# A change to a kernel

A Trainium2 kernel in Tile. Each change is traced through the code before it is run; then its result is given, and at the end why.

## The inputs

From the reference program:

~~~python
D_MODEL = 1024
BATCH = 1
SEQ = 512
DEPTH = 1
HEAD_DIM = 64
MEM_LEN = 256
GRID_W = 64
NA_HEADS = D_MODEL // (2 * HEAD_DIM)
NA_WIN_ROWS = 8
NA_WIN_COLS = 16
DIL_PAIRS = ((128, 1), (512, 4), (2048, 16))
DIL_GROUPS = len(DIL_PAIRS)
DIL_HEADS_PER_GROUP = D_MODEL // (4 * HEAD_DIM)
DIL_HEADS = DIL_GROUPS * DIL_HEADS_PER_GROUP
DIL_BLOCK = 128
MEM_HEADS = 4
T5_BUCKETS = 32
T5_MAX_DIST = 1024
N_GROUPS = 4
EXPERTS_PER_GROUP = 8
N_EXPERTS = N_GROUPS * EXPERTS_PER_GROUP
TOP_K = 2
D_EXPERT = D_MODEL // 2
MOE_BLOCK = 256
EPS = 1e-6
NEG_INF = -1e30
NA_W = NA_HEADS * HEAD_DIM
DIL_W = DIL_HEADS * HEAD_DIM
DIL_OUT_W = DIL_HEADS_PER_GROUP * HEAD_DIM
MEM_W = MEM_HEADS * HEAD_DIM
IN_COLS = 3 * NA_W + 3 * DIL_W + MEM_W
MIX_W = NA_W + DIL_OUT_W + MEM_W
IN_SPLITS = (NA_W, 2 * NA_W, 3 * NA_W, 3 * NA_W + DIL_W, 3 * NA_W + 2 * DIL_W, 3 * NA_W + 3 * DIL_W)
kernel_name = 'hybrid_natten_dilated_memory_hmoe_encoder'
_drawn_inputs = setup_inputs
def setup_inputs(seed: int = 0) -> dict:
    key = jax.random.key(seed)
    ks = jax.random.split(key, 18)
    f32 = jnp.float32
    def nrm(k, shape, sc):
        return jax.random.normal(k, shape, f32) * sc
    L = DEPTH
    return {
        'x': nrm(ks[0], (BATCH, SEQ, D_MODEL), 1.0),
        'mem': nrm(ks[1], (BATCH, MEM_LEN, D_MODEL), 1.0),
        'g_mix': 1.0 + nrm(ks[2], (L, D_MODEL), 0.02),
        'w_in': nrm(ks[3], (L, D_MODEL, IN_COLS), D_MODEL ** -0.5),
        'qk_gain': 1.0 + nrm(ks[4], (L, 3, 2, HEAD_DIM), 0.02),
        'na_rpb': nrm(ks[5], (L, NA_HEADS, 2 * NA_WIN_ROWS - 1, 2 * NA_WIN_COLS - 1), 0.1),
        't5_table': nrm(ks[6], (T5_BUCKETS, DIL_HEADS), 0.1),
        'g_mem': 1.0 + nrm(ks[7], (L, D_MODEL), 0.02),
        'w_mem_kv': nrm(ks[8], (L, D_MODEL, 2 * MEM_W), D_MODEL ** -0.5),
        'w_out': nrm(ks[9], (L, MIX_W, D_MODEL), MIX_W ** -0.5),
        'g_ffn': 1.0 + nrm(ks[10], (L, D_MODEL), 0.02),
        'w_r1': nrm(ks[11], (L, D_MODEL, N_GROUPS), D_MODEL ** -0.5),
        'b_r1': nrm(ks[12], (L, N_GROUPS), 0.01),
        'w_r2': nrm(ks[13], (L, D_MODEL, N_EXPERTS), D_MODEL ** -0.5),
        'b_r2': nrm(ks[14], (L, N_EXPERTS), 0.01),
        'w1': nrm(ks[15], (L, N_EXPERTS, D_MODEL, D_EXPERT), D_MODEL ** -0.5),
        'w3': nrm(ks[16], (L, N_EXPERTS, D_MODEL, D_EXPERT), D_MODEL ** -0.5),
        'w2': nrm(ks[17], (L, N_EXPERTS, D_EXPERT, D_MODEL), D_EXPERT ** -0.5),
    }
def setup_inputs(seed=0):
    import zlib
    import numpy as np
    out = dict(_drawn_inputs(seed))
    spreads = {}
    factors = {'g_mix': 3.76,
     'qk_gain': 4.464,
     'na_rpb': 2.933,
     't5_table': 3.163,
     'g_mem': 8.0,
     'b_r1': 23.648,
     'b_r2': 31.448,
     'g_ffn': 8.0}
    for name, (base, spread) in spreads.items():
        noise = np.random.default_rng([zlib.crc32(name.encode()), seed]).standard_normal(out[name].shape)
        drawn = base * np.exp(spread * noise) if base else spread * noise
        out[name] = jnp.asarray(drawn.astype(out[name].dtype))
    for name, factor in factors.items():
        out[name] = (out[name] * factor).astype(out[name].dtype)
    return out
~~~

## The kernel

This version passes the check below. Parts that the changes do not touch are left out, as marked.

~~~python
import math
from contextlib import ExitStack
import numpy as np
import concourse.bass as bass
import concourse.tile as tile
from concourse import mybir
from concourse.act_sets import SETS
from concourse.masks import make_identity
from concourse._compat import with_exitstack
F32 = mybir.dt.float32
F32R = mybir.dt.float32r
BF16 = mybir.dt.bfloat16
I32 = mybir.dt.int32
U32 = mybir.dt.uint32
AF = mybir.ActivationFunctionType
ALU = mybir.AluOpType
AX = mybir.AxisListType
PS = bass.MemoryType.PSUM
DR = bass.MemoryType.DRAM
P = 128
S = 512
D = 1024
KT = D // P
M = 256
NE = 32
NPAIR = 16
CAP = 64
FAR = 1024
F = 512
EPS = 1e-6
NEG = -1e30
RING = "k2 b q k1 h h g g m m h h d e j k v w".split()
AGAIN = ["k0", "va"] + RING
LN_EXP = [s.name for s in SETS].index("natural_log_exp_and_others")
NA_KEYS = ((64, 248), (0, 248), (0, 248), (0, 192))
NA_COL = (0, 184, 184, 432)
QA, KA, VA, QD, KD, VD, QM = 0, 512, 1024, 1536, 2304, 3072, 3840
@with_exitstack
def tile_encoder(ctx: ExitStack, tc, x, mem, g_mix, g_mem, g_ffk, w_in, w_kv, w_out, gains,
                 na_tab, dil_tab, w_r, b_r, w1, w3, w2, out):
    nc = tc.nc
    V = nc.vector
    cst = ctx.enter_context(tc.tile_pool(name="cst", bufs=1))
    drp = ctx.enter_context(tc.tile_pool(name="drp", bufs=1, space=DR))
    gov = drp.tile([S, NE], F32, name="gov")
    xd = drp.tile([S, D], F32, name="xd")
    man = ExitStack()
    man.enter_context(tc.manual_schedule())
    def xtile(name, n=D):
        return cst.tile([P, 4, n], F32, name=name, tag="x", padded_shape=[P, 4, D])
    rk = ctx.enter_context(tc.tile_pool(name="rk", bufs=1))
    big = ctx.enter_context(tc.tile_pool(name="big", bufs=1))
    BUFS = {"q": 1, "g": 2, "h": 4, "b": 1, "m": 2, "k0": 1, "k1": 1, "k2": 1, "va": 1}
    x_sb = xtile("x_sb")
    gx = cst.tile([P, KT], F32, name="gx")
    gm = cst.tile([P, KT], F32, name="gm")
    gfk = cst.tile([P, 2, KT], F32, name="gfk")
    gn = cst.tile([P, 6], F32, name="gn")
    nc.scalar.add_instruction(mybir.InstLoadActFuncSet(
        name=nc.get_next_instruction_name(), engine=mybir.EngineType.Activation, ins=[], outs=[],
        act_func_set_id=LN_EXP))
    nc.scalar.dma_start(gx, g_mix)
    nc.scalar.dma_start(gn, gains)
    nc.scalar.dma_start(gm, g_mem)
    ident = cst.tile([P, P], F32, name="ident")
    make_identity(nc, ident)
    keep = ExitStack()
    r1 = keep.enter_context(tc.tile_pool(name="r1", bufs=1))
    def granule(kind, name, dt=F32):
        return big.tile([P, 4, 512], dt, name=name, tag=kind, bufs=BUFS[kind])
    att_stack = ExitStack()
    r3 = att_stack.enter_context(tc.tile_pool(name="r3", bufs=1, side="right"))
    for tag, n in (("kvm", 4), ("qTm", 4), ("dtmp", 2), ("vt", 2), ("vt", 2)):
        r3.tile([P, n * 256], F32, name="place", tag=tag, bufs=2 if tag == "vt" else 1)
    r2 = att_stack.enter_context(tc.tile_pool(name="r2", bufs=1, side="right"))
    wr = r2.tile([P, KT, 36], F32, name="wr")
    br = r2.tile([P, 36], F32, name="br")
    ps_stack = ExitStack()
    ps = ps_stack.enter_context(tc.tile_pool(name="ps", bufs=1, space=PS))
    def bank(tag, bufs, name):
        return ps.tile([P, 512], F32, name=name, tag=tag, bufs=bufs)
    NPT = 3
    pts, lgs = [0], set()
    def pt(name):
        pts[0] += 1
        return bank("pt", NPT, name)
    def pt_wait(n=1):
        while pts[0] > NPT - n:
            yield
            yield
    def lg_wait(*js):
        while any(j in lgs for j in js):
            yield
            yield
        lgs.update(js)
    active, soft_q, out_q = [], [], []
    urgency = {}
    def start(q):
        if q and q[0][0]():
            g = q.pop(0)[1]
            active.append(g)
            urgency[g] = 0
    def advance(g):
        try:
            u = next(g)
            urgency[g] = 5 if u is None else u
        except StopIteration:
            active.remove(g)
    def phase():
        for g in sorted(active, key=lambda g: urgency.get(g, 5)):
            advance(g)
    def join(g):
        active.append(g)
        advance(g)
    def step(products=None, before=None):
        pts[0] = 0
        lgs.clear()
        start(out_q)
        start(out_q)
        start(soft_q)
        phase()
        if products:
            products()
        phase()
        if before:
            before()
    def rstd_ops(st):
        return [
            ("V", 0.07, lambda: V.tensor_scalar(st[:, 1], st[:, 0], 1.0 / D, EPS, op0=ALU.mult, op1=ALU.add)),
            ("A", 0.1, lambda: nc.scalar.activation(st[:, 2], st[:, 1], AF.Ln)),
            ("A", 0.1, lambda: nc.scalar.activation(st[:, 2], st[:, 2], AF.Exp, scale=-0.5)),
            ("V", 0.07, lambda: V.tensor_mul(st[:, 3], st[:, 2], st[:, 2])),
            ("V", 0.07, lambda: V.tensor_mul(st[:, 3], st[:, 3], st[:, 1])),
            ("V", 0.07, lambda: V.tensor_scalar(st[:, 3], st[:, 3], -0.5, 1.5, op0=ALU.mult, op1=ALU.add)),
            ("V", 0.07, lambda: V.tensor_mul(st[:, 3], st[:, 3], st[:, 2])),
        ]
    def rstd_end(st):
        for _, _, op in rstd_ops(st):
            op()
        return st[:, 3]
    NW, NG = 7, 18
    first_w = granule("q", "wq", F32R)
    for tag in [f"mix{a}{c}" for a in range(3) for c in "hl"] + [f"w{i}" for i in range(4, 2 * NW)] + ["mix3h", "mix3l"]:
        r1.tile([P, 512], F32R, name="place", tag=tag)
    slots = [2 * NW - (8 * NG + 16) % (2 * NW)]
    def pieces(n):
        def piece():
            i = slots[0] % (2 * NW)
            slots[0] += 1
            t = first_w[:, i] if i < 4 else r1.tile([P, 512], F32R, name="wp", tag=f"w{i}")
            return t.rearrange("p (a b) -> p a b", b=n)
        return [piece(), piece()]
    def halves(src, dst, eng=None):
        nc.scalar.activation(dst[0], src, AF.Copy)
        (eng or nc.gpsimd).tensor_sub(dst[1], src, dst[0])
        return dst
    amid, rows_ready = {}, []
    class Group:
        def __init__(self, src, col, post, order="nat", steps=4, rows=None, dims=False):
            self.src, self.col, self.post, self.order, self.steps, self.dims = src, col, post, order, steps, dims
            self.left, self.rows = steps, hT if rows is None else rows
            self.hi, self.lo = [], []
        @property
        def done(self):
            return self.left == 0
        def load(self, parts=1):
            self.raw = granule("g", "wc").rearrange("p a (b c) -> p (a b) c", c=2 * P)
            src = self.src[:, self.col:self.col + 2 * P].rearrange("(k p) c -> p k c", p=P)
            for i in range(0, KT, KT // parts):
                ks = slice(i, i + KT // parts)
                nc.sync.dma_start(self.raw[:, ks], src[:, ks])
        def split(self, q, eng=None):
            s = self.raw[:, 2 * q:2 * q + 2]
            h, l = halves(s, pieces(2 * P), eng)
            for k in range(2):
                self.hi.append(h[:, k])
                self.lo.append(l[:, k])
        def tokens(self, a):
            if self.order == "rot":
                return [slice(a * P - 64, a * P + 64)] if a else [slice(0, 64), slice(S - 64, S)]
            return [slice(a * P, (a + 1) * P)]
# ... lines 182 to 203 left out
    def by_col(t):
        return t.rearrange("p (c r) -> p r c", r=8)
    def by_row(t):
        return t.rearrange("p (r c) -> p r c", r=8)
    def by_tok(t):
        return t.rearrange("p (s j) -> p s j", j=4)
    def places(dst, src, a, order, rot):
        n = a * P
        if order == "cls":
            return [(dst.rearrange("p (j s) -> p s j", j=4)[:, 32 * a:32 * a + 32], by_tok(src))]
        if order == "col":
            d, s = by_col(dst)[:, 2 * a:2 * a + 2], src.rearrange("p (r c) -> p r c", r=2)
            return [(d[:, :, 8:64], s[:, :, 0:56]), (d[:, :, 0:8], s[:, :, 56:64])] if rot else [(d, s)]
        if not rot:
            return [(dst[:, n:n + P], src)]
        if a == 3:
            return [(dst[:, n + 64:n + P], src[:, 0:64]), (dst[:, 0:64], src[:, 64:P])]
        return [(dst[:, n + 64:n + P + 64], src)]
    def qk_post(g, a, p, gi, order, rot, fac, dst):
# ... lines 223 to 225 left out
        sq = r2.tile([P, 2 * P], F32, name="sq", tag="sq", bufs=1)
        raw = r2.tile([P, 4, 64], F32, name="raw", tag="raw", bufs=4)
        w = r2.tile([P, 3, 4], F32, name="rw", tag="rw", bufs=5)
# ... lines 229 to 255 left out
    def v_post(g, a, p, fac, dst):
        yield
        yield 1
        nc.scalar.activation(dst, p[:, 0:2 * P], AF.Copy, scale=fac(a))
        g.left -= 1
    def v_edge(g, p):
        yield
        yield 1
        nc.scalar.activation(box_v["d"][0:64, 0, 0:256], p[0:64, 0:256], AF.Copy, scale=fac[0:64, 0, 0, 0:1])
        nc.scalar.activation(box_v["e"][0:64], p[0:64, 256:512].rearrange("p (h d) -> p h d", h=2), AF.Copy,
                             scale=fac[0:64, 2, 0, 0:1])
        g.left -= 1
    def v_turn(g, b, p, order, fac, dst):
        yield
        yield 0
        vt = r3.tile([P, S], F32, name="vt", tag="vt", bufs=2)
# ... lines 272 to 288 left out
    def logits(qT, kT, q0, ks):
        lg = [bank(f"lg{j}", 1, f"lg{j}") for j in range(2)]
        for k0, n, c0 in ks:
            for j in range(2):
                nc.tensor.matmul(lg[j][:, c0:c0 + n], qT[j * 64:(j + 1) * 64, q0:q0 + P],
                                 kT[j * 64:(j + 1) * 64, k0:k0 + n], start=True, stop=True)
        return lg
    def softmax(lg, bias, lo, hi, pr, st, fill=True):
# ... lines 297 to 308 left out
    def chunks(hi):
        return [(c, min(P, hi - c)) for c in range(0, hi, P)]
    def transpose_p(pr, cs):
        q = pt("pT")
        for j in range(2):
            for n, (c, w) in enumerate(cs):
                o = (j * len(cs) + n) * P
                nc.tensor.transpose(q[:w, o:o + P], pr[:, j, c:c + w], ident)
        return q
    def evict_p(q, cs):
        m = len(cs)
        sv = r2.tile([P, 4, P], F32, name="pTs", tag="pT", bufs=2)[:, 0:2 * m].rearrange("p (j c) q -> p j c q", c=m)
        qv = q[:, 0:2 * m * P].rearrange("p (j c q) -> p j c q", j=2, c=m)
        if all(w == P for c, w in cs):
            V.tensor_copy(sv, qv)
        else:
            for n, (c, w) in enumerate(cs):
                V.tensor_copy(sv[:w, :, n], qv[:w, :, n])
        return sv
    def pv(acc, sv, v, cs):
        for n, (c, w) in enumerate(cs):
            for j in range(2):
                nc.tensor.matmul(acc[j * 64:(j + 1) * 64, :], v(n, j)[:w, :], sv[:w, j, n, :],
                                 start=(n == 0), stop=(n == len(cs) - 1), skip_group_check=True)
    turn = [0]
    accs = {}
    live = [0]
    def acc_of(g):
        if g not in accs:
            accs[g] = bank("pv", 1, "acc")
        return accs[g]
    def ptile(name):
        live[0] += 1
        return r2.tile([P, 2, 256], F32, name=name, tag="pr", bufs=NPR)
    NPR = 4
    mixh, mixl, mixb = [None] * 8, [None] * 8, {}
    done_last = []
    def mix_tiles(k):
        t = granule("m", "mixm", F32R)
        for i in range(2):
            mixh[k // 2 * 2 + i], mixl[k // 2 * 2 + i] = t[:, 2 * i], t[:, 2 * i + 1]
    def mix_store(k, src, a=None):
        if k < 4:
            if a not in mixb:
                mixb[a] = [r1.tile([P, 4, P], F32R, name="mixb", tag=f"mix{a}{c}") for c in "hl"]
            h, l = [t[:, k] for t in mixb[a]]
        else:
            if mixh[k] is None:
                mix_tiles(k)
            h, l = (mixh[k], mixl[k]) if len(src.shape) == 2 else (by_col(mixh[k]), by_col(mixl[k]))
        nc.scalar.activation(h, src, AF.Copy)
        V.tensor_sub(l, src, h)
    def unit(g, place, a, qT, kT, ks, bias, lo, hi, v, vready, after, last, then=None):
# ... lines 362 to 365 left out
        st = r2.tile([P, 2, 4], F32, name="st", tag="st", bufs=6)
# ... lines 367 to 393 left out
    def dil_unit(hp, g, i, left):
        yield from lg_wait(0, 1)
        if g == 0:
# ... lines 397 to 404 left out
            else:
                if i % 2 == 0:
                    dil["p", i // 2] = r3.tile([P, 2, 2, 256], F32, name="dp0", tag=("qTm", "kvm")[i // 2])
# ... lines 408 to 410 left out
        else:
# ... lines 412 to 418 left out
            pr = r1.tile([P, 2, 2, P], F32, name="dp1", tag=f"mix{2 * hp + i // 2}{'hl'[i % 2]}")
# ... lines 420 to 430 left out
    def dil_merge(hp, box):
        stt = dil[hp, "st"]
        yield
        cl = r2.tile([P, 4, 2, 2, 2], F32, name="cl", tag="nat", bufs=2)
        nat = r2.tile([P, 4, 2, 2, 2], F32, name="nat", tag="nat", bufs=2)
# ... lines 436 to 454 left out
        w = r2.tile([P, 6, 4, 2], F32, name="mrg", tag="mrg", bufs=2)
# ... lines 456 to 469 left out
        al = r2.tile([P, 4, 4], F32, name="al", tag="al", bufs=1)
# ... lines 471 to 486 left out
        acl = r2.tile([P, 4, 2, 2], F32, name="acl", tag="acl", bufs=2)
        V.tensor_copy(acl.rearrange("p j g h -> p (j g h)"), q[:, 0:16])
        box.append((w, acl))
    def dil_pv(hp, g, i, box, turn_of, vready):
# ... lines 491 to 516 left out
            def v(c, j):
                h = h0 + j
                return box_v["e"][:, hp, j * 64:(j + 1) * 64] if i + c == 4 else box_v["d"][:, i + c, h * 64:(h + 1) * 64]
# ... lines 520 to 527 left out
        if i == 3 and g == 1:
            tmp = r3.tile([P, 512], F32, name="dtmp", tag="dtmp", bufs=1)
# ... lines 530 to 540 left out
    def qk_tile(base, key):
        kind = (base in (QA, KA), key)
        if kind not in qk_pairs:
            qk_pairs[kind] = granule(f"k{key}", "qk")
        i = 2 * (base in (KA, KD))
        return qk_pairs[kind][:, i:i + 2]
    hTg = {c: [granule("h", f"hT{c}{j}", F32R) for j in range(2)] for c in "hl"}
    hT = {c: [g[:, k, :] for g in hTg[c] for k in range(4)] for c in "hl"}
    mT2 = {c: [r1.tile([P, 2, M], F32R, name=f"mT{c}{q}", tag=f"mix{q}{c}") for q in range(4)] for c in "hl"}
    mT = {c: [mT2[c][k // 2][:, k % 2, :] for k in range(KT)] for c in "hl"}
    fac = cst.tile([P, 5, 2, 4], F32, name="fac")
    box_v = {}
    def facs(kind):
        return [lambda a, i=i: fac[:, kind, i, a:a + 1] for i in range(2)]
    def qk(base, gi, order, rot, dd, key):
        def post(g, a, p):
            if key not in dd:
                dd[key] = qk_tile(base, key)
                if base == QA:
                    na_prefetch(0)
                    na_prefetch(1)
            return qk_post(g, a, p, gi, order, rot, facs(0), dd[key])
        return Group(w_in, base + key * 256, post)
    mm = {}
    def mem_k(g, a, p):
        if "kv" not in mm:
            mm["kv"] = r3.tile([P, 2, 2, M], F32, name="kvm", tag="kvm")
        return qk_post(g, a, p, 5, "nat", False, facs(4), mm["kv"][:, 0])
    def mem_v(g, a, p):
        return v_post(g, a, p, facs(4)[0], mm["kv"][:, 1, a])
    def mem_q(g, a, p):
        if "q" not in mm:
            mm["q"] = r3.tile([P, 2, S], F32, name="qTm", tag="qTm")
        return qk_post(g, a, p, 4, "col", False, facs(0), mm["q"])
    def dil_v(w):
        def post(g, a, p):
            if "d" not in box_v:
                t = xtile("vd")
                box_v["d"], box_v["row"], box_v["e"] = t[:, :, 0:768], t[:, :, 768:768 + P], t[:, 0:2, 768 + P:D]
            if w == 0 and a == 0:
                return v_edge(g, p)
            if w:
                return v_turn(g, a, p, "cls", fac[:, 1, 0], box_v["d"][:, :, 256 * w + a * P:256 * w + (a + 1) * P])
            return v_post(g, a, p, facs(2)[0], box_v["d"][:, a, 0:256])
        return Group(w_in, VD + 256 * w, post, "nat" if w else "rot", dims=w > 0)
    def na_v(n):
        def post(g, b, p):
            if "a" not in box_v:
                box_v["a"] = granule("va", "va")
            return v_turn(g, b, p, "col", fac[:, 3, 0], box_v["a"][:, :, (2 * n + b) * P:(2 * n + b + 1) * P])
        return Group(w_in, VA + 256 * n, post, dims=True)
# ... lines 592 to 602 left out
    def room():
        return live[0] < NPR
# ... lines 605 to 607 left out
    def dil_logits(hp, g):
        for i in range(4):
            soft_q.append((lambda: gk[2 * g].done and (g == 1 or hp == 0 or turn[0] > TM[1]), dil_unit(hp, g, i, left[hp])))
    def mem_unit(hp, a):
        yield from unit(TM[hp], a, a, mm["q"][:, hp], mm["kv"][:, 0, hp], [(0, M, 0)], None, 0, M,
                        lambda c, j: mm["kv"][:, 1, c, (2 * hp + j) * 64:(2 * hp + j + 1) * 64], lambda: vm.done,
                        lambda acc, place: mix_store(6 + hp, acc) if a == 3 else None, a == 3)
    for hp in range(2):
        dil[hp, "st"] = r2.tile([P, 4, 3, 2, 4], F32, name="dst", tag="dst", bufs=2)
# ... lines 617 to 630 left out
    def na_prefetch(n):
        if n < len(na_order) and n not in nab:
            hp, a = na_order[n]
            lo, hi = NA_KEYS[a]
            if not nab:
                box_v["b"] = rk.tile([P, 2, 2, 256], F32, name="nab", tag="G")
            nab[n] = box_v["b"][:, n % 2]
            nc.scalar.dma_start(nab[n][:, :, 0:hi - lo],
                                na_tab[2 * hp:2 * hp + 2, :, NA_COL[a]:NA_COL[a] + hi - lo].rearrange("h p c -> p h c"))
    def na_unit(n, hp, a):
        lo, hi = NA_KEYS[a]
        ks = [(384, 128, 0), (0, 64, 128)] if a == 3 else [(128 * a + lo, hi - lo, lo)]
        def after(acc, place):
            mix_store(hp, acc[:, place], a)
            if hp == 3:
                done_last.append(a)
        yield from unit(TA[hp], a if hp < 2 else a % 2 * 2 + hp - 2, a, qTa[hp // 2][:, hp % 2], kTa[hp // 2][:, hp % 2], ks,
                        lambda j: nab[n][:, j], lo, hi,
                        lambda c, j: box_v["a"][:, (a + c) % 4, (2 * hp + j) * 64:(2 * hp + j + 1) * 64], lambda: av[hp // 2].done,
                        after, a == 3 and hp != 2, lambda: na_prefetch(n + 2))
    for n, (hp, a) in enumerate(na_order):
        soft_q.append((lambda hp=hp: ak[hp // 2].done and room(), na_unit(n, hp, a)))
    st = r2.tile([P, 4, 4], F32, name="rst", tag="rst", bufs=2)
    def rows_turn(a):
        q = [bank(f"lg{j}", 1, "rT") if a % 2 else pt("rT") for j in range(2)]
        for k in range(KT):
            nc.tensor.transpose(q[k // 4][:, k % 4 * P:(k % 4 + 1) * P], x_sb[:, a, k * P:(k + 1) * P], ident)
        return q
    def rows_split(a, q, *others):
        others = list(others) + [lambda: None] * 4
        ts = []
        for j in range(2):
            t = r2.tile([P, 2, 256], F32, name="rt", tag="pr", bufs=NPR).rearrange("p a (b c) -> p (a b) c", c=P)
# ... lines 664 to 673 left out
    def rows_squares(a):
        junk = r2.tile([P, D], BF16, name="junk", tag="pT", bufs=2)
        if a >= 2:
            V.tensor_tensor_reduce(junk, x_sb[:, a], x_sb[:, a], 1.0, 0.0, ALU.mult, ALU.add, st[:, 0, a:a + 1])
        else:
            nc.scalar.activation(junk, x_sb[:, a], AF.Square, accum_out=st[:, 0, a:a + 1])
    rdr = drp.tile([S], F32, name="rdr")
    def fac_now():
        V.tensor_copy(fac[:, 0, 0], rstd_end(st))
        factor(0)
        rows_ready.append(True)
# ... lines 685 to 708 left out
    def factor(n):
        V.scalar_tensor_tensor(fac[:, n, 1], fac[:, n, 0], 1.0 / 64, fac[:, n, 0], op0=ALU.mult, op1=ALU.mult)
    mem_sb = granule("m", "mem_sb")
    ms = [[mem_sb[:, 2 * a + f] for f in range(2)] for a in range(2)]
    def mem_rows():
# ... lines 714 to 717 left out
        sm = r2.tile([P, 4, 4], F32, name="rst", tag="rst", bufs=2)
        for a in range(2):
            for f in range(2):
                junk = r2.tile([P, 512], BF16, name="junk", tag="pT", bufs=2)
# ... lines 722 to 738 left out
                V.scalar_tensor_tensor(fac[:, 4, 1, 0:2], fac[:, 4, 0, 0:2], 1.0 / 64, fac[:, 4, 0, 0:2], op0=ALU.mult, op1=ALU.mult)
    def consts_late():
        yield
        nc.scalar.dma_start(wr, w_r.rearrange("(k p) c -> p k c", p=P))
        nc.scalar.dma_start(br, bass.AP(tensor=b_r.tensor, offset=b_r.offset, ap=[[0, P], [1, 36]]))
        nc.scalar.dma_start(gfk, g_ffk)
        yield
        yield
        yield
        yield
        V.tensor_tensor(wr, wr, gfk[:, 1].unsqueeze(2).to_broadcast([P, KT, 36]), op=ALU.mult)
    def load_x(*rows, n=1):
        for a in rows:
            for c in range(0, D, D // n):
                nc.sync.dma_start(x_sb[:, a, c:c + D // n], x[a * P:(a + 1) * P, c:c + D // n])
    q = pt("warm")
    for k in range(14):
        nc.tensor.transpose(q[:, k % 4 * P:(k % 4 + 1) * P], ident, ident)
    load_x(0, n=2)
    groups[0].load(4)
    load_x(1, 2, 3)
    groups[1].load()
    for a in range(2):
        for f in range(2):
            nc.sync.dma_start(ms[a][f], mem[a * P:(a + 1) * P, f * 512:(f + 1) * 512])
    for h in range(4):
        nc.sync.dma_start(dt[:, h], dil_tab[h])
    q = rows_turn(0)
    groups[0].split(0)
    def split_rest():
        groups[0].split(2, V)
        groups[0].split(3)
    rows_split(0, q, lambda: groups[0].split(1), *([lambda: None] * 2), split_rest)
    def rows_next():
        rows_split(1, rows_turn(1))
        for g in range(3):
            V.tensor_scalar_mul(gn[:, 2 * g:2 * g + 1], gn[:, 2 * g:2 * g + 1], 0.125)
    for a in range(2):
        rows_squares(a)
    amid[0, 2] = rows_next
    active += [rows_late(), mem_rows()]
    wo_raw, wo_parts, wo_big = {}, {}, {}
    def load_wo(n, hk):
        t = granule("g", "wo")
        nc.sync.dma_start(t, w_out[hk * 512:(hk + 1) * 512, n * 512:(n + 1) * 512].rearrange("(k p) c -> p k c", p=P))
        wo_raw[n, hk] = t
    turns = [(pr, w) for pr in range(NPAIR) for w in range(3)]
    turns[-4], turns[-3] = turns[-3], turns[-4]
    order = [(pr, w, q, h) for pr, w in turns for q in range(2) for h in range(2)]
    order[2:6] = order[4:6] + order[2:4]
    wt, rings, loaded = {}, {}, [0]
    def rows_of(t):
        return t.rearrange("p (a b) c -> p a (b c)", b=2)
    def w2_rows(e):
        return w2[e].rearrange("(p k) c -> p k c", k=4)
    def load_w(count=1):
        for _ in range(count):
            n = loaded[0]
            if n >= len(order):
                return
            loaded[0] += 1
            pr, w, q, h = order[n]
            e = pr + 16 * h
            kind = RING[n] if n < len(RING) else AGAIN[(n - len(RING)) % len(AGAIN)]
            if kind in BUFS:
                t = granule(kind, f"w{w}_{e}_{q}")
            else:
                t = rings[kind].tile([P, 4, 512], F32, name=f"w{w}_{e}_{q}", tag="ring" + kind, bufs=RING.count(kind))
            wt[pr, w, q, h] = t
            if w == 1 and pr == NPAIR - 1 and q == 1:
                for k in (0, 2) if h else ():
                    for i in range(2):
                        nc.sync.dma_start(wt[pr, w, q, i][:, k:k + 2], w3[pr + 16 * i].rearrange("(p k) c -> p k c", k=KT)[:, 4 + k:6 + k, :])
            elif w < 2:
                nc.sync.dma_start(t, (w1, w3)[w][e].rearrange("(p k) c -> p k c", k=KT)[:, 4 * q:4 * q + 4, :])
            elif pr < NPAIR - 1:
                nc.sync.dma_start(rows_of(t), w2_rows(e)[:, 2 * q:2 * q + 2, :])
            elif n < len(order) - 2:
                nc.sync.dma_start(t, w2_rows(e)[:, :, q * 512:(q + 1) * 512])
            elif n == len(order) - 1:
                for f, c in ((slice(0, 4), 0), (slice(0, 2), 256), (slice(2, 4), 256)):
                    for i in range(2):
                        nc.sync.dma_start(wt[pr, w, q, i][:, f, c:c + 256], w2_rows(pr + 16 * i)[:, f, 512 + c:512 + c + 256])
    def wo_split(n, k):
        if n == 0:
            dst = [t[:, 0] for t in pieces(512)]
        else:
            t = wo_big[k // 2]
            dst = t[:, k % 2, :], t[:, 2 + k % 2, :]
        wo_parts[n, k] = halves(wo_raw[n, k // 4][:, k % 4, :], dst)
    loads = [g.load for g in groups[2:]] + [lambda n=n, hk=hk: load_wo(n, hk) for n, hk in ((0, 1), (1, 1), (0, 0))]
    loads.pop(0)()
    for n, g in enumerate(groups):
        for a in range(g.steps):
            def products():
                post = g.products(a)
                if post:
                    active.append(post)
            def before():
                qs = range(a * 4 // g.steps, (a + 1) * 4 // g.steps)
                if n == 0:
                    qs = ((), (0,), (1, 2), (3,))[a]
                for q in qs:
                    if g is groups[-1]:
                        wo_split(0, 4 + q)
                    else:
                        groups[n + 1].split(q)
                if a == g.steps - 1:
                    loads.pop(0)()
                if n == 5 and a == 0:
                    active.append(consts_late())
            step(products, before)
    for k in (2, 3, 0, 1):
        wo_big[k] = granule("h", "wob", F32R)
    def x_rows(dram, a, n=D):
        return bass.AP(tensor=dram.tensor, offset=dram.offset + 16 * a * D, ap=[[D, 16], [64 * D, 8], [1, n]])
    def until(ready):
        n = 0
        while not ready():
            step()
            n += 1
            assert n < 100
    until(lambda: turn[0] > T0[1])
    x1 = xtile("x1")
    for a in range(4):
        nc.scalar.dma_start(x1[:, a], x_rows(x, a))
    def small(name, shape, dt=F32):
        return rk.tile(shape, dt, name=name)
# ... lines 867 to 874 left out
    lg = r2.tile([P, 4, 36], F32, name="lgt")
    O = small("O", [P, 2, 4, NE], BF16)
# ... lines 877 to 882 left out
    at = small("at", [P, 4])
# ... lines 884 to 893 left out
    def G_tile():
        return rk.tile([P, 4, P], F32, name="G", tag="G", padded_shape=[P, 8, P])
    xr, xr2, Gs, first_x = [], [], [], []
    class Task:
        def __init__(self, eng, dur, fn, deps):
            self.block = block[0]
            self.eng, self.dur, self.fn, self.deps, self.users = eng, dur, fn, [d for d in deps if d], []
            for d in self.deps:
                d.users.append(self)
            self.start, self.way = None, None
    tasks, block = [], [0]
    def task(eng, dur, fn, *deps):
        tasks.append(Task(eng, dur, fn, deps))
        return tasks[-1]
    def run_tasks():
        LAT = {"P": 0.15, "V": 0.13, "A": 0.2, "G": 0.15}
        def way(t):
            if t.way is None:
                t.way = t.dur + max([way(u) + (LAT[t.eng] if u.eng == t.eng != "P" else 0.2 if u.eng != t.eng else 0) for u in t.users], default=0)
            return t.way
# ... lines 914 to 932 left out
    NF = 3
    FIRST, LISTED = wop_order[:NF], wop_order[NF:]
    LEAD = 1.0
    def route():
        x_done, sq_done, lgt_done, free_lg, tb_done, pt_free, rl_done, mb_done, wop_prev, f_done = {}, {}, {}, {}, {}, [], {}, {}, [], {}
        parts, last_p, x_got = {}, [], {}
        def add_x(a, n, p):
            sl = x1[:, a, n * 512:(n + 1) * 512]
            V.tensor_add(sl, sl, p)
        def square(a, n):
            junk = r3.tile([P, 512], BF16, name="junk", tag="dtmp", bufs=1)
            nc.scalar.activation(junk, x1[:, a, n * 512:(n + 1) * 512], AF.Square, accum_out=sqs[:, a, n:n + 1])
        def rows(a):
            st = {}
            def turn_x(n):
                st["q", n] = bank("pt", NPT, "tTp")
                for k in range(4):
                    c = n * 512 + k * P
                    nc.tensor.transpose(st["q", n][:, k * P:(k + 1) * P], x1[:, a, c:c + P], ident)
            def copy(n):
                if "tT" not in st:
                    st["tT"] = r3.tile([P, 2, 512], F32, name="tT", tag=("qTm", "kvm")[a % 2])
                nc.scalar.activation(st["tT"][:, n], st["q", n], AF.Copy)
            def logits_x(n):
                if n == 1:
                    st["l"] = bank(f"lg{a % 2}", 1, "rl")
                for k in range(4):
                    nc.tensor.matmul(st["l"][:, 0:36], st["tT"][:, n, k * P:(k + 1) * P], wr[:, 4 * n + k, :],
                                     start=(n == 1 and k == 0), stop=(n == 0 and k == 3))
            rl = None
            for n in (1, 0):
                t = task("P", 0.46, lambda n=n: turn_x(n), x_done.get((a, n)), *pt_free[-NPT:][:1] if len(pt_free) >= NPT else ())
                c = task("A", 0.57, lambda n=n: copy(n), t, rl_done.get(a - 2))
                pt_free.append(c)
# ... lines 967 to 975 left out
            def full():
                if a % 2 == 0:
                    xr2.append(granule(("k0", "va")[a // 2], "xr"))
                xr.append(xr2[a // 2][:, 2 * (a % 2):2 * (a % 2) + 2].rearrange("p a b -> p (a b)"))
                nc.scalar.activation(xr[a], x1[:, a], AF.Copy, scale=r)
            def store():
                nc.scalar.dma_start(xd[a * P:(a + 1) * P], xr[a])
# ... lines 983 to 985 left out
        def choose(a, lgt):
            st, used = {}, [0]
            def temp(*shape):
                n = used[0]
                used[0] += math.prod(shape)
                s = slice(n, used[0])
                return lambda: st["scr"][:, s].rearrange("p (k e) -> p k e", k=shape[0]) if len(shape) == 2 else st["scr"][:, s]
            d4, bias, ge, mm, d, fm, ps_, ix = temp(4), temp(4), temp(4), temp(16), temp(NE), temp(NE), temp(2), temp(2)
            C, Cg, best, where = temp(2, 16), temp(2, 16), temp(8), temp(8)
            G4, FL, o, g = lg[:, a, 0:4], lg[:, a, 4:36], O[:, :, a], gt[:, :, a]
            def m(i):
                return mm()[:, i:i + 1]
            def v(dur, fn, *deps):
                return task("V", dur, fn, *deps)
            def first():
                st["scr"] = r2.tile([P, 4, 64], F32, name="scr", tag="raw", bufs=4).rearrange("p h d -> p (h d)")
                V.tensor_reduce(m(0), G4, axis=AX.X, op=ALU.max)
# ... lines 1003 to 1012 left out
            def rank_mm():
                st["q"] = bank(f"lg{a % 2}", 1, "rk")[:, 0:NE]
                nc.tensor.matmul(st["q"], ones, half, start=True, stop=False)
                for b in range(a):
                    nc.tensor.matmul(st["q"], ones, mb[:, b], start=False, stop=False)
                for k in range(2):
                    nc.tensor.matmul(st["q"], upper, o[:, k], start=False, stop=(k == 1))
# ... lines 1020 to 1023 left out
            def slots():
                if not Gs:
                    Gs.append(G_tile())
                V.tensor_scalar(Gs[0][:, a], places_, at[:, a:a + 1], None, op0=ALU.is_equal)
# ... lines 1028 to 1036 left out
            def e(dur, fn, *deps):
                return task(eng, dur * slow, fn, *deps)
            c_ = e(0.1, lambda: E.tensor_add(C(), o[:, :, 0:16], o[:, :, 16:32]), o0, o1)
            def v0():
                t = (r3, r2)[a // 2].tile([P, S], F32R, name="val", tag=("vt", "pT")[a // 2], bufs=2)
                st["A"], st["v"] = t[:, 0:256].rearrange("p (k s) -> p k s", k=2), t[:, 256:352].rearrange("p (k v e) -> p k v e", k=2, v=3)
                E.tensor_scalar(st["v"][:, :, 0], C(), pos1[:, a:a + 1], None, op0=ALU.mult)
# ... lines 1044 to 1051 left out
            A_ = [e(0.24, lambda k=k: E.tensor_scalar(st["A"][:, k], places_, ps_()[:, k:k + 1], None, op0=ALU.is_equal), t[k], v_) for k in range(2)]
            def first_gather():
                if a == 0:
                    first_x.append(bank("pj", 2, "xq"))
                for k in range(4):
                    nc.tensor.matmul(first_x[0][:, k * P:(k + 1) * P], xr[a][:, k::KT], Gs[0][:, a],
                                     start=(a == 0 and k == 0), stop=(a == 3), skip_group_check=True)
            x_got[a] = task("P", 0.9, first_gather, G_last[-1], f_done[a], x_got.get(a - 1), last_p[0], x_done[LISTED[-2]])
            def table():
                if a == 0:
                    tb[0] = bank("pv", 1, "tb")
                for k in range(2):
                    nc.tensor.matmul(tb[0][:, 0:48], st["A"][:, k], st["v"][:, k].rearrange("p v e -> p (v e)"),
                                     start=(a == 0 and k == 0), stop=(a == 3 and k == 1))
            tb_done[a] = task("P", 0.1, table, A_[1], A_[0], v2, tb_done.get(a - 1))
        for a, n in LISTED:
            block[0] = a
            def mm(a=a, n=n):
                wo_products(a, n, (0, 1, 2, 3))
                parts[a, n] = pos[n]
            p = task("P", 2.75, mm, *wop_prev[-2:-1], *last_p)
            last_p[:] = [p]
            x_done[a, n] = task("V", 0.67, lambda a=a, n=n: add_x(a, n, parts[a, n]), p)
            wop_prev.append(x_done[a, n])
            sq_done[a, n] = task("A", 0.8, lambda a=a, n=n: square(a, n), x_done[a, n])
        G_last = []
        for a in range(4):
            block[0] = a
            rows(a)
        task("P", 3.0, lambda: None, x_got[3])
        run_tasks()
    ON_DVE = (3,)
    tab = small("tab", [P, 32])
    slot = small("slot", [P, 4, 16])
    gate = small("gate", [P, 16])
    tb = [None]
    def wo_post(a, n, p, last):
        yield 6
        sl = x1[:, a, n * 512:(n + 1) * 512]
        V.tensor_add(sl, sl, p)
        if last:
            junk = r3.tile([P, 512], BF16, name="junk", tag="dtmp", bufs=1)
            nc.scalar.activation(junk, sl, AF.Square, accum_out=sqs[:, a, n:n + 1])
    pos = {}
    def wo_products(a, n, ks):
        p = pos[n] = bank("pj", 2, "wop")
        for k in ks:
            h, l = wo_parts[n, k]
            mh, ml = [t[:, k] for t in mixb[a]] if k < 4 else (mixh[k][:, a * P:(a + 1) * P], mixl[k][:, a * P:(a + 1) * P])
            nc.tensor.matmul(p, mh, h, start=(k == ks[0]), stop=False)
            nc.tensor.matmul(p, mh, l, start=False, stop=False)
            nc.tensor.matmul(p, ml, h, start=False, stop=(k == ks[-1]))
    def ready(ks):
        return lambda: all(mixh[k] for k in ks)
    for n in range(2):
        for a in range(4):
            def products():
                wo_products(a, n, (4, 5, 6, 7))
                join(wo_post(a, n, pos[n], False))
            def before():
                for w, k in (((1, 4 + a),), ((0, a), (1, a)))[n]:
                    wo_split(w, k)
                if a == 3 and n == 0:
                    load_wo(1, 0)
                if a == 2 and n == 1:
                    load_w(4)
                if a == 3 and n == 1:
                    load_w(4)
            until(ready((4, 5, 6, 7)))
            step(products, before)
    for a, n in FIRST:
        def products():
            wo_products(a, n, (0, 1, 2, 3))
            join(wo_post(a, n, pos[n], True))
        until(lambda: a in done_last)
        step(products)
    until(lambda: not active)
    assert not soft_q and not out_q
    route()
    load_w(2)
    keep.close()
    moe = ExitStack()
    ring_ = moe.enter_context(tc.tile_pool(name="ringd", bufs=1, reuse_waits="tile"))
    for kind in "dejk":
        rings[kind] = ring_
        ring_.tile([P, 4, 512], F32, name="place", tag="ring" + kind)
    load_w(4)
    att_stack.close()
    wk_ = moe.enter_context(tc.tile_pool(name="wk", bufs=1, side="right", reuse_waits="tile"))
    rings["v"] = rings["w"] = wk_
    for tag, n, bufs in (("rows", 4, 2), ("xT", 2, 4), ("u", 2, 1), ("uT", 2, 1), ("ringw", 8, 1), ("ringv", 8, 1)):
        for _ in range(bufs):
            wk_.tile([P, n * 256], F32, name="place", tag=tag, bufs=bufs)
    def scale_x(q, half):
        xT = wk_.tile([P, 4, P], F32, name="xT", tag="xT", bufs=4)
        V.tensor_tensor(xT, q, gfk[:, 0, 4 * half:4 * half + 4].unsqueeze(2).to_broadcast([P, 4, P]), op=ALU.mult)
        return xT
    xT = [scale_x(first_x[0].rearrange("p (k s) -> p k s", k=4), 0)]
    none = small("none", [P, 16])
    V.tensor_scalar(none, tb[0][:, 0:16], 0.0, 4096.0, op0=ALU.is_equal, op1=ALU.mult)
    V.scalar_tensor_tensor(none, tb[0][:, 0:16], -1.0, none, op0=ALU.add, op1=ALU.add)
    where_ = small("where", [P, 16], U32)
    V.tensor_copy(where_, none)
    rows_in = [wk_.tile([P, D], F32, name="rows", tag="rows", bufs=2) for _ in range(2)]
    for t in rows_in:
        nc.gpsimd.memset(t, 0.0)
    def rows_load(pr):
        if pr < NPAIR:
            nc.gpsimd.indirect_dma_start(out=rows_in[pr % 2], out_offset=None, in_=xd,
                                         in_offset=bass.IndirectOffsetOnAxis(ap=where_[:, pr:pr + 1], axis=0),
                                         bounds_check=S - 1, oob_is_err=False)
    for pr in (1, 2):
        rows_load(pr)
    for a in range(4):
        V.tensor_scalar(slot[:, a], tb[0][:, 0:16], float(a * P), None, op0=ALU.subtract)
    V.tensor_copy(tab, tb[0][:, 16:48])
    V.tensor_add(gate, tab[:, 0:16], tab[:, 16:32])
    ps_stack.close()
    ps2 = moe.enter_context(tc.tile_pool(name="ps2", bufs=1, space=PS, reuse_waits="tile"))
    def trp(name):
        return ps2.tile([P, 4, P], F32, name=name, tag="ct", bufs=5)
    def one_hot(pr):
        ot = wk_.tile([P, 4, P], F32R, name="ot", tag="ot", bufs=2)
        V.tensor_tensor(ot, iota.unsqueeze(1).to_broadcast([P, 4, P]), slot[:, :, pr:pr + 1].to_broadcast([P, 4, P]), op=ALU.is_equal)
        return ot
    def gather_first():
        q = trp("xTp")
        for k in range(4, KT):
            for a in range(4):
                nc.tensor.matmul(q[:, k - 4], xr[a][:, k::KT], Gs[0][:, a], start=(k == 4 and a == 0), stop=(a == 3), skip_group_check=True)
        return scale_x(q, 1)
    def turn_rows(pr):
        nxt = []
        for half in range(2):
            q = trp("xTp")
            for k in range(4):
                nc.tensor.transpose(q[:, k], rows_in[pr % 2][:, 4 * half + k::KT], ident)
            nxt.append(scale_x(q, half))
        rows_load(pr + 2)
        return nxt
    def up_tile(w):
        return ps2.tile([P, F], F32, name=f"h{w}", tag="hy", bufs=3)
    def up_half(pr, w, q, p):
        for k in range(4 * q, 4 * q + 4):
            for h in range(2):
                nc.tensor.matmul(p[h * 64:(h + 1) * 64, :], xT[k // 4][:, k % 4, h * 64:(h + 1) * 64], wt[pr, w, q, h][:, k % 4, :],
                                 start=(k == 0), stop=(k == KT - 1), skip_group_check=True)
            if k % 4 == 3:
                load_w(2)
    def up(pr, w):
        p = up_tile(w)
        for q in range(2):
            up_half(pr, w, q, p)
        return p
    def combine(pr, c0, n, ot, yh, yl):
        def chunks():
            for a in range(4):
                c = ps2.tile([P, 512], F32, name="c", tag="ct", bufs=5)
                nc.tensor.matmul(c, ot[:, a], yh, start=True, stop=False)
                nc.tensor.matmul(c, ot[:, a], yl, start=False, stop=True)
                sl = x1[:, a, c0:c0 + n]
                V.tensor_add(sl, sl, c)
        return chunks
    ovi = small("ovi", [1, 1], I32)
    ovp = small("ovp", [P, 1])
    def leftover():
        wkb = wk_.tile([P, 2, 4, NE], F32, name="wkb", tag="uT", bufs=1, padded_shape=[P, 4, 4, NE])
        for h in range(2):
            V.tensor_scalar(rank[:, :, 16 * h:16 * h + 16], rank[:, :, 16 * h:16 * h + 16], float(CAP + h * FAR), None, op0=ALU.is_gt)
        V.tensor_mul(wkb, O, rank.unsqueeze(1).to_broadcast([P, 2, 4, NE]))
        V.tensor_mul(wkb, wkb, gt.unsqueeze(3).to_broadcast([P, 2, 4, NE]))
        V.tensor_mul(rank, rank, mb)
        V.tensor_add(wkb[:, 0], wkb[:, 0], wkb[:, 1])
        nc.scalar.dma_start(gov.rearrange("(a p) e -> p a e", p=P), wkb[:, 0])
        V.tensor_reduce(ovp, rank.rearrange("p a e -> p (a e)"), axis=AX.X, op=ALU.add)
    def count():
        q = ps2.tile([P, 512], F32, name="ovq", tag="ct", bufs=5)
        nc.tensor.matmul(q[0:1, 0:1], ovp, onef, start=True, stop=True)
        V.tensor_copy(ovi, q[0:1, 0:1])
    load_w(2)
    between = []
    p_first = []
    def gate_half(pr):
# ... lines 1235 to 1243 left out
        u = wk_.tile([P, F], F32, name="u", tag="u", bufs=1)
        nc.scalar.activation(u, p1, AF.Silu)
        return u
    def hidden(pr, u):
# ... lines 1248 to 1259 left out
        uT = wk_.tile([P, 4, P], F32, name="uT", tag="uT", bufs=1)
# ... lines 1261 to 1264 left out
    def expert_out(pr, uT):
        ot = one_hot(pr)
        ys = [ps2.tile([P, 512], F32, name="y", tag="hy", bufs=3) for _ in range(2)]
        for q in range(2):
            for n, y in enumerate(ys):
# ... lines 1270 to 1274 left out
                if q:
                    yh, yl = [wk_.tile([P, 512], F32R, name="y" + c, tag="y" + c, bufs=2) for c in "hl"]
                    nc.scalar.activation(yh, y, AF.Copy, scale=gate[:, pr:pr + 1])
                    V.scalar_tensor_tensor(yl, y, gate[:, pr:pr + 1], yh, op0=ALU.mult, op1=ALU.subtract)
                    between.append(combine(pr, n * 512, 512, ot, yh, yl))
            load_w(2)
    def last_out(pr, uT):
        ot = one_hot(pr)
        yt, y2 = {}, {}
        def products(c0, n, fs):
            if c0 not in yt:
                yt[c0] = ps2.tile([P, 512], F32, name="y", tag="hy", bufs=3)[:, 0:n]
            for f in fs:
                for h in range(2):
                    nc.tensor.matmul(yt[c0][h * 64:(h + 1) * 64, :], uT[:, f, h * 64:(h + 1) * 64],
                                     wt[pr, 2, c0 // 512, h][:, f, c0 % 512:c0 % 512 + n],
                                     start=(f == 0), stop=(f == 3), skip_group_check=True)
        def gated(c0, n):
            yh, yl = [wk_.tile([P, 512], F32R, name="y" + c, tag="xT" if c0 else "y" + c, bufs=4 if c0 else 2)[:, 0:n] for c in "hl"]
            nc.scalar.activation(yh, yt[c0], AF.Copy, scale=gate[:, pr:pr + 1])
            V.scalar_tensor_tensor(yl, yt[c0], gate[:, pr:pr + 1], yh, op0=ALU.mult, op1=ALU.subtract)
            y2[c0] = yh, yl
        def spread_out(c, c0, n, a):
            for k, y in enumerate(y2[c0]):
                nc.tensor.matmul(c, ot[:, a], y, start=(k == 0 and c0 != 768), stop=(k == 1), skip_group_check=True)
        def store(c, c0, a):
            sl = x1[:, a, c0:c0 + 512]
            V.tensor_add(sl, sl, c)
            (nc.sync, nc.scalar)[a % 2 if c0 else 0].dma_start(x_rows(out[:, c0:c0 + 512], a, 512), sl)
        def first(*blocks):
            for a in blocks:
                c = ps2.tile([P, 512], F32, name="c", tag="ct", bufs=5)
                spread_out(c, 0, 512, a)
                store(c, 0, a)
# ... lines 1309 to 1317 left out
        cs = [ps2.tile([P, 512], F32, name="c", tag="ct", bufs=5) for a in range(4)]
# ... lines 1319 to 1336 left out
    with tc.If(flag > 0):
        with tc.tile_pool(name="ov", bufs=1) as ov, tc.tile_pool(name="ovps", bufs=1, space=PS) as ovs:
            with tc.For_i(0, NE) as e:
                ws = []
                for w, (src, kk) in enumerate(((w1, KT), (w3, KT), (w2, 4))):
                    t = ov.tile([P, kk, KT * 512 // kk], F32, name=f"ow{w}")
# ... lines 1343 to 1345 left out
                for a in range(4):
                    gv = ov.tile([P, 1], F32, name="gv")
                    nc.sync.dma_start(gv, gov[a * P:(a + 1) * P, bass.ds(e, 1)])
                    t = ov.tile([P, D], F32, name="ovt")
                    nc.sync.dma_start(t, xd[a * P:(a + 1) * P])
                    o = ov.tile([P, D], F32, name="ovo")
                    nc.sync.dma_start(o, x_rows(out, a))
                    tT = ov.tile([P, KT, P], F32, name="ovtT")
                    for k in range(KT):
                        q = ovs.tile([P, P], F32, name="ovq1")
# ... lines 1356 to 1358 left out
                    for w in range(2):
                        p = ovs.tile([P, F], F32, name=f"ovh{w}")
# ... lines 1361 to 1363 left out
                    u = ov.tile([P, F], F32, name="ovu")
                    nc.scalar.activation(u, hp[0], AF.Silu)
                    V.tensor_mul(u, u, hp[1])
                    uT = ov.tile([P, 4, P], F32, name="ovuT")
                    for f in range(4):
                        q = ovs.tile([P, P], F32, name="ovq1")
                        nc.tensor.transpose(q, u[:, f * P:(f + 1) * P], ident)
                        V.tensor_copy(uT[:, f], q)
                    for n in range(2):
                        y = ovs.tile([P, 512], F32, name="ovy")
# ... lines 1374 to 1378 left out
def _tables(na_rpb, t5_table):
# ... lines 1380 to 1384 left out
    for a, kc0, nk in ((0, 0, 23), (1, 8, 31), (3, 40, 24)):
# ... lines 1386 to 1388 left out
        kr = np.tile(np.arange(8), nk)
# ... lines 1390 to 1393 left out
    def bucket(rel):
        n = np.abs(rel)
        nf = np.maximum(n, 1).astype(np.float32)
        large = 8 + (np.log(nf / np.float32(8)) / np.float32(math.log(128.0)) * np.float32(8)).astype(np.int32)
        return (rel > 0) * 16 + np.where(n < 8, n, np.minimum(large, 15))
# ... lines 1399 to 1421 left out
def kernel(**inputs):
# ... lines 1423 to 1428 left out
    for name, v in lay.items():
        arrays[f"in_{name}_dram"] = v
        args.append(nc.dram_tensor(f"in_{name}_dram", v.shape, mybir.dt.from_np(v.dtype), kind="ExternalInput").ap())
    args.append(nc.dram_tensor("out_0_dram", (S, D), F32, kind="ExternalOutput").ap())
# ... lines 1433 to 1437 left out
~~~

## The check

Each version is built for the chip and then run in the instruction-level simulator with its race detector on. The run must end, and the outputs must be finite and agree with the reference within bounds. A version can fail by a data race, a semaphore race, a deadlock, NaN or inf, wrong values, a read of memory that it has not written, or a refusal by the build. The simulator fills memory that was never written with NaN and refuses most reads of bytes that still belong to an earlier tile. Tile gives a tile its slot at its first write; tiles of one tag take their slots in the order in which the code first writes them, while other ready work may be reordered; a deadlock over slots is found when the kernel is built.

## Change 1, to the kernel above

~~~diff
--- before.py
+++ after.py
@@ -29,8 +29,7 @@
 F = 512
 EPS = 1e-6
 NEG = -1e30
-RING = "k2 b q k1 h h g g m m h h d e j k v w".split()
-AGAIN = ["k0", "va"] + RING
+RING = "k2 b q k1 h h g g k0 va m m h h d e j k v w".split()
 LN_EXP = [s.name for s in SETS].index("natural_log_exp_and_others")
 NA_KEYS = ((64, 248), (0, 248), (0, 248), (0, 192))
 NA_COL = (0, 184, 184, 432)
@@ -799,7 +798,7 @@
             loaded[0] += 1
             pr, w, q, h = order[n]
             e = pr + 16 * h
-            kind = RING[n] if n < len(RING) else AGAIN[(n - len(RING)) % len(AGAIN)]
+            kind = RING[n % len(RING)]
             if kind in BUFS:
                 t = granule(kind, f"w{w}_{e}_{q}")
             else:
@@ -1128,7 +1127,7 @@
     until(lambda: not active)
     assert not soft_q and not out_q
     route()
-    load_w(2)
+    load_w(4)
     keep.close()
     moe = ExitStack()
     ring_ = moe.enter_context(tc.tile_pool(name="ringd", bufs=1, reuse_waits="tile"))
~~~

### Trace

1. Hunk by hunk.
 - Hunk 1: `RING` grows from 18 kinds to 20, with `k0 va` put after `g g`. `AGAIN` goes.
 - Hunk 2: `kind = RING[n % len(RING)]`, which decides the tag of each weight tile.
 - Hunk 3: `load_w(2)` after `route()` becomes `load_w(4)`. Tags touched are k0, va, m, m, one 8 KiB per partition granule each, from pool `big`. The DMAs are on `nc.sync`.

2. Kinds by index.
 - Before: n=0..7 k2 b q k1 h h g g; 8,9 m m; 10..17 h h d e j k v w; 18,19 k0 va; 20 k2.
 - After: n=0..7 are the same; 8 k0; 9 va; 10,11 m m; 12..19 h h d e j k v w; 20 k2.
 - From n=20 on the two sequences agree: old `AGAIN[(20-18)%20]` is k2 and new `RING[0]` is k2. `order` has 16*3*4 = 192 entries, so the last is n=191, kind RING[11] = m in both.

3. Do the ring tags still meet opened pools? Two `load_w(4)` calls give n=0..7. The call after `route()` gives 8..11 (k0 va m m), all in `BUFS`. After `ring_` opens, `load_w(4)` gives 12..15 (h h d e), and the later `load_w(2)` gives 16,17 (j k). v and w come at 18,19, with `rings["v"] = rings["w"] = wk_` already set. No KeyError, and each ring pool serves the same kinds at the same place as before.

4. Is the steady ring still safe, now two tiles further ahead? Taking expert-half calls in order, call c consumes tiles 2c-2 and 2c-1 and then loads 16+2c and 17+2c, which reuse the tags of 2c-4 and 2c-3. For c=2 that is n=20,21 over tiles 0,1, consumed at c=1. For c=20 it is n=56,57 over 36,37, consumed at c=19. The matmuls of a call precede its `load_w(2)` in the text, so later trips close for the plain order. The swap in `turns` near the end is matched by hidden consumers (`last_out` is partly left out).

5. Who holds k0 and va when n=8,9 ask for them? Both have one buffer: `"k0": 1`, `"va": 1`. The attention users (`qk_tile`, `na_v`) are finished once `until(lambda: not active)` and `assert not soft_q` pass. Inside `route`, though, `full` does `xr2.append(granule(("k0", "va")[a // 2], "xr"))`: rows a=0,1 go into k0 and a=2,3 into va. These `xr` tiles are written by `nc.scalar.activation(xr[a], x1[:, a], AF.Copy, scale=r)`.

6. Are all reads of `xr` over by the end of `route()`? `store` and `first_gather` run inside it. `first_gather` forms only k=0..3, and `xT` starts as a one-element list with half 0. `gather_first` forms k in `range(4, KT)` with `nc.tensor.matmul(q[:, k - 4], xr[a][:, k::KT], Gs[0][:, a], ...)` for a=0..3, so it reads both k0 and va. Its call is in unprinted lines, but its `def` stands after the changed `load_w(4)`, so any call comes later in the code. It cannot be dropped: `up_half` for q=1 indexes `xT[k // 4]` at 1. The suspicion stays open.

7. What does the old code do here? It loaded m, m at this place and reached k0, va only at n=18,19, two calls into the expert loop. The exact place of `gather_first` relative to that is unprinted, but that order could be met; the new one puts the overwrite before the last reader on every path.

8. Follow the slot. The DMA for n=8 is the first write of a new k0 tile. The slot is freed only once the `xr` tile's accessors are done, the matmuls of `gather_first` included. Those come later in the code, and the body is under `tc.manual_schedule()`, entered through `man` with no close printed before this point. With code order kept, the load needs a release that stands behind it, and the release needs a reader that stands behind the load. va at n=9 repeats this.

9. Could it be a silent overwrite? Slot ownership follows the tile's accessors, so the load waits instead of racing. Free reordering could let `gather_first` go first, since it needs `xr`, `Gs` and a PSUM `ct` tile, none from this DMA. The manual schedule makes that escape unlikely.

10. Forecast: the index arithmetic and later ring trips hold, but n=8,9 claim the single k0 and va slots while `xr` awaits `gather_first`. The build should find a slot deadlock.

Verdict before the run: it deadlocks (chance of passing: 7 in 100).

### Result

The version passed the check. It also gave the right result on a Trainium2 chip.

## Why change 1 passed

A near version deadlocked:

~~~text
DeadlockException: Deadlock detected!
Tile xr_4623 (needed by I-4624, InstActivation from kernel.py::979) is waiting for a slot of tag 'k0' of pool 'big' (bufs=1); all of that tag's slots are held by w2_0_0_4485.
If the tiles on a line above must be live at the same time, raise bufs= for their tag or give some of them another tag.
  line 1432, in kernel: with _tile.TileContext(nc) as tc:
~~~

From that version to this one:

~~~diff
--- before.py
+++ after.py
@@ -1114,5 +1114,5 @@
                     load_wo(1, 0)
                 if a == 2 and n == 1:
-                    load_w(5)
+                    load_w(4)
                 if a == 3 and n == 1:
                     load_w(4)
~~~

The riskiest place is the tag `k0` (and `va`), with one buffer each. `full` in `route` takes both for the `xr` rows, and n=8 and n=9 now ask for them. Before `route()` the calls `load_w(4)` and `load_w(4)` load only n=0..7. The call after `route()` takes 8..11, so `xr` is written into `k0` first and `w2_0_0` second.

The near version's `load_w(5)` brings that count to 9. Index 8 is `w2_0_0` in `k0`, and the message says that `xr_4623`, written by an activation, waits for a slot held by `w2_0_0_4485`. Likely the cycle closes because that weight is read only in pair 0's expert output, which needs the gathered `xr` (the body is partly left out).

Here the load waits for `gather_first`, a later reader, which does not wait for the load: it reads `xr` and `Gs`, and its output goes to a `ct` bank. Pair 0's w1 and w3 tiles are n=0..7, issued earlier on `nc.sync`, so they do not stand behind the waiting load. The deciding rule is the check's: a tile gets its slot at its first write, in code order within a tag, while other ready work may go ahead. The result also covers the chip.

The trace in hindsight. Step 8 went wrong: "the release needs a reader that stands behind the load". Standing later in the code was taken as depending on the load. `gather_first` uses `nc.tensor.matmul(q[:, k - 4], xr[a][:, k::KT], Gs[0][:, a], ...)`, on another engine, with no operand from the load on `nc.sync`. Step 9 named this way out and dropped it on `manual_schedule`, without a line that supports that for two different engines.

Step 2's claim that the kinds agree from n=20 on is also false: from there they agree only in the first eight of each turn of twenty (n=20..27, 40..47 and so on). At n=28 the old kind is `AGAIN[10]`, m, and the new is `RING[8]`, k0. At n=191 the old is `AGAIN[13]`, h, and the new is m. Step 4's count holds: 18 tiles are loaded before the loop against 16 before, and 20 slots make a tile reuse that of n-20. Steps 3, 5 and 6 hold.

To carry over. When a prefetch is moved ahead so that it takes a single-buffer tag earlier, check whether the tag's previous tile is first written before it in the code, and whether that tile's remaining readers need the prefetched data or anything queued behind it, or are themselves queued behind it on its engine; a reader on another engine that merely comes later in the code makes no cycle.
